# A change to a kernel

A Trainium2 kernel in raw Bass. Each change is traced through the code before it is run; then its result is given, and at the end why.

## The inputs

From the reference program:

~~~python
D_MODEL = 1024
BATCH = 1
SEQ = 256
DEPTH = 1
PLE_DIM = 256
HEAD_DIM = 64
A_Q_HEADS = 8
A_KV_HEADS = 2
A_GROUP = A_Q_HEADS // A_KV_HEADS
A_WINDOW = 128
B_HEADS = 8
B_PATTERNS = ((128, 1), (512, 4), (2048, 16))
N_HEADS_TOTAL = A_Q_HEADS + B_HEADS
A_Q = A_Q_HEADS * HEAD_DIM
A_KV = A_KV_HEADS * HEAD_DIM
B_W = B_HEADS * HEAD_DIM
D_IN = A_Q + 2 * A_KV + 3 * B_W
D_MIX = A_Q + B_W
D_FF = 2816
NUM_BUCKETS = 32
MAX_DISTANCE = 2048
BLOCK = 128
EPS = 1e-6
NEG_INF = -1e30
DEPTH_2 = 2
CTX_LEN = 256
GRID_W = 64
N_HEADS = 8
N_KV_HEADS = 2
KV_GROUP = N_HEADS // N_KV_HEADS
HEAD_DIM_2 = 128
ATTN_WIDTH = N_HEADS * HEAD_DIM_2
KV_WIDTH = N_KV_HEADS * HEAD_DIM_2
ROPE_AXIS_DIM = HEAD_DIM_2 // 2
ROPE_THETA = 10000.0
Q_BLOCK = 128
HYENA_WIDTH = D_MODEL // 2
HYENA_PROJ = 3 * HYENA_WIDTH
SHORT_CONV = 3
FILTER_EMB = 33
FILTER_BANDS = (FILTER_EMB - 1) // 2
FILTER_HIDDEN = 64
FILTER_OUT_GAIN = 0.05
DECAY_TARGET = 1e-2
FAST_DECAY_PCT = 0.3
SLOW_DECAY_PCT = 1.5
def setup_inputs(seed=0):
    out = dict(first_inputs(seed))
    for name, value in second_inputs(seed + 1).items():
        if name != "x":
            out[name + "_2"] = value
    return out
def setup_inputs(seed=0):
    import zlib
    import numpy as np
    out = dict(_drawn_inputs(seed))
    spreads = {}
    factors = {'sinks': 8.0,
     'ffn2_post_g': 3.675,
     'ple_pre_g': 4.846,
     'ctx_2': 3.844,
     'b_mod_2': 4.042,
     'q_norm_2': 8.0,
     'k_norm_2': 8.0,
     'conv_b_2': 8.0,
     'filt_freq_2': 3.848}
    for name, (base, spread) in spreads.items():
        noise = np.random.default_rng([zlib.crc32(name.encode()), seed]).standard_normal(out[name].shape)
        drawn = base * np.exp(spread * noise) if base else spread * noise
        out[name] = jnp.asarray(drawn.astype(out[name].dtype))
    for name, factor in factors.items():
        out[name] = (out[name] * factor).astype(out[name].dtype)
    return out
~~~

## The kernel

This version passes the check below. Parts that the changes do not touch are left out, as marked.

~~~python
from contextlib import ExitStack
import numpy as np
import concourse.bass as bass
from concourse import mybir
F32 = mybir.dt.float32
F32R = mybir.dt.float32r
ALU = mybir.AluOpType
ACT = mybir.ActivationFunctionType
AX = mybir.AxisListType
P = 128
D = 1024
KT = D // P
TX = 256
TB = 2 * TX
# ... lines 15 to 39 left out
def shape_tables():
# ... lines 41 to 56 left out
    row = np.repeat(np.arange(TX // 64, dtype=np.float32), 64)
    col = np.tile(np.arange(64, dtype=np.float32), TX // 64)
# ... lines 59 to 80 left out
    scale = np.full((TX, 1), 2.0 / TB)
    scale[0] = 1.0 / TB
# ... lines 83 to 87 left out
def param_rows():
    tiles = [
        [("ffn1_pre_g", 8), ("ffn1_post_g", 8), ("attn_pre_g", 8), ("attn_post_g", 8), ("ffn2_pre_g", 8),
         ("ffn2_post_g", 8), ("ple_pre_g", 8), ("ple_post_g", 8), ("b_out", 8), ("b_in", 18),
         ("norm_mix_2", 16), ("norm_final_2", 8), ("q_norm_2", 2), ("k_norm_2", 2)],
# ... lines 93 to 96 left out
    at, used = {}, []
    for g, names in enumerate(tiles):
        row = 0
        for name, rows in names:
            at[name] = (g, row, rows)
            row += rows
        used.append(row)
    return at, used
PAR_AT, PAR_USED = param_rows()
# ... lines 106 to 111 left out
for _name, _n in STAGES:
    FIRST[_name] = TOTAL
# ... lines 114 to 119 stand in the diff
    if t < 20:
        return t % 3
# ... lines 122 to 144 left out
def two_blocks_kernel(nc, d):
    with ExitStack() as ctx:
        sems = {}
        def S(name):
            if name not in sems:
                sems[name] = ctx.enter_context(nc.semaphore(name))
            return sems[name]
        K = 1024
# ... lines 153 to 155 left out
        def at(name, shape, off, dt=F32):
            assert off + 4 * int(np.prod(shape[1:])) <= slab, name
            return nc.alloc_sbuf_tensor_at(name, shape, dt, offset=base + off)
        X = at("X", [P, KT, TB], 0)
# ... lines 160 to 177 left out
        A = 144 * K
# ... lines 179 to 185 left out
        FB, TU = at("FB", [P, KT, TX], A + 8 * K), at("TU", [P, KT, TX], A + 16 * K)
# ... lines 187 to 211 left out
        YF, OUTS = at("YF", [P, KT, TX], A + 16 * K), at("OUTS", [P, 2, D], A + 24 * K)
# ... lines 213 to 217 left out
        RT = at("RT", [P, TB], 200 * K)
        PAR = at("PAR", [P, 4, P], 202 * K)
        IDENT, ONES = at("IDENT", [P, P], 204 * K), at("ONES", [P, P], 204 * K + 512)
# ... lines 221 to 226 left out
        GM = sm("GM", [P, 2, 2, 8, 2])
        HG = sm("HG", [P, 2, 8])
        SC = sm("SC", [P, 10 + 8 * 32])
        STD, RC = sm("STD", [P, 32]), sm("RC", [P, 32])
        NM, SMX, RS = sm("NM", [P, 2, 8]), sm("SMX", [P, 2, 8]), sm("RS", [P, 2, 8])
        SINK, SE = sm("SINK", [P, 2, 8]), sm("SE", [P, 2, 8])
        EPSC = sm("EPSC", [P, 2])
        PS = ctx.enter_context(nc.psum_tensor("PS", [P, 8, 512], F32))
        bias_rows = nc.dram_tensor("bias_rows", (16, 384), F32).ap()
        def par(name, first=0, n=1):
            g, row, rows = PAR_AT[name]
            return PAR[:, g, row + first:row + first + n]
        def over_tokens(ap, n):
            return ap.unsqueeze(2).broadcast_to([P, ap.shape[1], n])
        def over_tiles(ap, n):
            return ap.unsqueeze(1).broadcast_to([P, n, ap.shape[1]])
# ... lines 243 to 251 left out
        def acc(m, n):
            return PS[:, m, :] if n == TB else PS[:, m // 2, m % 2 * TX:m % 2 * TX + TX]
        def acc_ready(eng, stage, inst, m, n):
            banks = KT if n == TB else KT // 2
            b = m if n == TB else m // 2
            if b < banks - 1:
                eng.wait_ge(S("acc"), (0, 3, 6, 13)[inst] + b + 1)
            else:
# ... lines 260 to 265 stand in the diff
            dims = " ".join("abc"[:len(src.shape)])
            flat = src.rearrange(f"{dims} -> ({dims})") if len(src.shape) > 1 else src
            width = FH if g == 3 else P
            eng.dma_start(GS[row:row + rows, g, 0:width], flat.rearrange("(r n) -> r n", n=width)).then_inc(S(f"in_par{g}"), 16)
        block = ctx.enter_context(nc.Block())
        @block.sync
        def _(sp):
            def load(i, c, src, dst, half=lambda ap, t: ap[:, t * (ap.shape[1] // 2):(t + 1) * (ap.shape[1] // 2), :]):
                if c >= RING:
                    sp.wait_ge(S("lo_done"), lin(i, 3, c - RING + 1))
                for t in range(2):
                    sp.dma_start(half(dst(RAW[:, c % RING, :]), t), half(src, t)).then_inc(S(f"raw{c % RING}"), 16)
# ... lines 278 to 281 left out
            def mod_load(t):
# ... lines 283 to 292 left out
                src = d["w_mod_2"][layer][P * k:P * k + P, 2048 * r:2048 * r + 2048]
                sp.dma_start(MRAW[mod_slot(t)][:, :, :], src.rearrange("p (b n) -> p b n", b=4)).then_inc(S(f"mod_raw{mod_slot(t)}"), 16)
# ... lines 295 to 334 left out
            def filter_tables(layer):
                if layer == 0:
                    sp.wait_ge(S("mod_used"), MODS)
                for dst, src in ((FW[layer][0][:, :], d["filt_w1_2"][layer]), (ZF[layer][:, :], d["zfeat"]),
                                 (FW[layer][1][:, :], d["filt_w2_2"][layer]), (FW[layer][2][:, :], d["filt_w3_2"][layer]),
                                 (FW4[:, :], d["filt_w4_2"][layer]), (DEC[:, :, :], d["decay"].rearrange("(t p) n -> p t n", p=P))):
                    sp.dma_start(dst, src).then_inc(S("filter"), 16)
# ... lines 342 to 345 left out
            def tables(layer):
# ... lines 347 to 354 left out
                for dst, src in ((IDFT[:, :, :], d["idft"].rearrange("(t p) n -> p t n", p=P)),
                                 (ROPE[:, :, :], d["rope"]), (ROT[:, :], d["rot"])):
                    sp.dma_start(dst, src).then_inc(S("tables"), 16)
            sp.dma_start(IDENT[:, :], d["ident"]).then_inc(S("in_ident"), 16)
# ... lines 359 to 399 left out
        def _(pool):
# ... lines 401 to 408 left out
            for dst, src in ((REL[:, :], d["rel_bias"]), (ONEHOT[:, :], d["onehot"]), (MASK[:, :], d["mask"])):
                pool.dma_start(dst, src).then_inc(S("in_bias"), 16)
            pool.dma_start(SINK[:, 0, :], d["sinks"].broadcast_to([P, 8])).then_inc(S("in_sink"), 16)
            def add_squares(count, n_norm):
                pool.wait_ge(S("n_sq"), KT * (n_norm + 1))
# ... lines 414 to 421 left out
            for b in range(2):
                src = bass.AP(tensor=bias_rows.tensor, offset=8 * b * 384, ap=[[1, P], [384, 8], [1, TX]])
                pool.dma_start(BIAS[b][:, :, :], src).then_inc(S("bias_in"), 16)
            def x_update(u):
                for k in range(KT):
                    pool.wait_ge(S("xt"), KT * u + k + 1)
                    pool.tensor_tensor(X[:, k, 0:TX], X[:, k, 0:TX], TU[:, k, :], ALU.add).then_inc(S("xu"), 1)
            def ctx_over_rms(inst):
                pool.wait_ge(S("n_rtc"), inst + 1)
                for k in range(KT):
                    pool.tensor_tensor(SQ2[:, k, TX:TB], X[:, k, TX:TB], RT[:, TX:TB], ALU.mult).then_inc(S("xrc"), 1)
# ... lines 433 to 456 left out
        def _(act):
            def split_w(i, c):
# ... lines 459 to 463 left out
                act.activation(WHI[:, c % RING, :], RAW[:, c % RING, :], ACT.Copy).then_inc(S("hi_done"), 1)
            def split_h(i, inst, stage, j, hb, shi, n):
# ... lines 466 to 468 left out
                act.activation(shi[:, j % RING, :, 0:n], hb[:, bass.ds(lin(i, 6, 2 * j), 2), 0:n], ACT.Copy)\
# ... lines 470 to 473 left out
            def mod_rows():
                act.wait_ge(S("mod_used"), MODS)
                act.activation(MROW[:, :], PS[:, 7, :], ACT.Copy).then_inc(S("mod_row"), 1)
# ... lines 477 to 479 left out
            def down(stage, inst, hb, shi, n):
# ... lines 481 to 486 left out
                    if inst == 1 and j in (4, 6, 8):
                        filter_sine(0, j // 2 - 2)
# ... lines 489 to 496 stand in the diff
                    act.activation(dst(k), src(k), ACT.Square).then_inc(S("n_sq"), 1)
            def gained(name, ready):
                for k in range(KT):
                    ready(k)
                    act.activation(AHI1[:, k, :], X[:, k, 0:TX], ACT.Identity, scale=par(name, k)).then_inc(S("act_hi"), 1)
                for k in range(0, KT, 4):
                    act.activation(SQ1[:, k:k + 4, :], X[:, k:k + 4, 0:TX], ACT.Square).then_inc(S("n_sq"), 4)
            def silus1(stage, inst, pre):
                def body(i, j, c):
# ... lines 506 to 508 left out
                    if i is None and j == 0:
                        norm_std(pre, 2)
                    act.wait_ge(S("gu"), lin(i, 3, FT * inst + j + 1))
                    act.activation(GU[:, j % RING, 0, :], GU[:, j % RING, 0, :], ACT.Silu).then_inc(S("sil"), 1)
                    if inst == 0 and i is None and j == 0:
                        act.wait_ge(S("p_ev"), 1)
                        act.activation(PHI[:, :, :], P32[:, :, :], ACT.Copy).then_inc(S("p_hi"), 1)
# ... lines 516 to 528 left out
            for v, name in enumerate(("c_2", "c_ctx_2")):
                act.activation(SC[:, 10:].rearrange("p (k n) -> p k n", n=32)[:, :, v], par(name, 0, 8), ACT.Silu).then_inc(S("sc"), 1)
            split_w(None, 1)
            for inst, (pre, post) in enumerate(((0, 1), (4, 5))):
# ... lines 533 to 539 left out
                gained("attn_pre_g", lambda k: act.wait_ge(S("xu"), k + 1))
# ... lines 541 to 553 left out
                for g in range(4):
                    s = g % 2
                    act.wait_ge(S("a_nm"), g + 1)
                    for b in range(8):
                        src = SB1[s][:, b, :] if b < 4 else SB0[s][:, b - 4, :]
# ... lines 559 to 571 left out
                for part in range(2):
                    for j in (range(3), range(3, 4))[part]:
                        split_w(None, FIRST["b1_out"] + j + AHEAD)
                    squares(lambda k: FB[:, k, :], lambda k: SQ1[:, k, :], lambda k: act.wait_ge(S("f_ev"), k // 2 + 1),
                            range(4 * part, 4 * part + 4))
                norm_std(3, 2)
                gained("ffn2_pre_g", lambda k: act.wait_ge(S("xu"), KT + k + 1))
            split_w(None, FIRST["ple_proj"] + AHEAD)
            gained("ple_pre_g", lambda k: act.wait_ge(S("xu"), 2 * KT + k + 1))
            def spectrum_out(ct):
                act.wait_ge(S("s_ct"), ct + 1)
                src = PS[:, 7 if ct == 3 else 2, :].rearrange("p (h n) -> p h n", h=2)
                act.activation((KR if ct < 2 else KIZ)[:, :, ct % 2, :], src, ACT.Copy).then_inc(S("s_ev"), 1)
                if ct == 0:
                    act.activation(KRX[:, :, :], src, ACT.Copy).then_inc(S("s_ev"), 1)
            def embedded_squares(j):
                act.wait_ge(S("f_ev"), 4 + j + 1)
                act.activation(SQ1[:, 2 * j:2 * j + 2, :], FB[:, 2 * j:2 * j + 2, :], ACT.Square).then_inc(S("n_sq"), 2)
            for j in range(4):
                if j == 0:
# ... lines 592 to 594 left out
                    norm_std(6, 2)
# ... lines 596 to 604 left out
            norm_std(7, 2)
            spectrum_out(2)
            split_w(None, FIRST["ple_gate"] + 3 + AHEAD)
            def mod_tile(first, k, v):
                return MOD[:, layer, first + k, v:v + 1]
# ... lines 610 to 622 stand in the diff
                       .then_inc(S("act_hi"), 1)
                if t == 4 and layer == 0:
                    ctx_modulated(inst, which, shift)
            def ctx_modulated(inst, which, shift, ks=range(KT)):
                for k in ks:
                    act.wait_ge(S("xrc"), KT * inst + k + 1)
                    act.activation(SQ2[:, k, TX:TB], SQ2[:, k, TX:TB], ACT.Identity,
                                   scale=GM[:, layer, which, k, 1:2], bias=mod_tile(shift, k, 1)).then_inc(S("xmc"), 1)
# ... lines 631 to 633 left out
            def ctx_hi(inst, k):
                act.wait_ge(S("xmc"), KT * inst + k + 1)
                act.activation(AHI2[:, k, TX:TB], SQ2[:, k, TX:TB], ACT.Copy).then_inc(S("ctx_hi"), 1)
            for layer in range(2):
# ... lines 638 to 643 left out
                for q in range(6):
# ... lines 645 to 648 left out
                    act.activation(QKV[:, 2 * q:2 * q + 2, 0:n], ring2(q, n), ACT.Copy).then_inc(S("qkv_ev"), 1)
# ... lines 650 to 655 left out
                if layer == 1:
                    act.wait_ge(S("f_k"), 1)
                    for h in range(2):
                        act.activation(KR[:, h, :, :], PS[:, 6:8, TX * h:TX * h + TX], ACT.Copy).then_inc(S("f_kc"), 1)
                    act.activation(KRX[:, :, :], PS[:, 6, :].rearrange("p (h n) -> p h n", h=2), ACT.Copy).then_inc(S("f_kc"), 1)
                def query_pair(pair):
# ... lines 662 to 666 left out
                    act.activation(q2, q2, ACT.Identity, scale=par("q_norm_2", layer)).then_inc(S("h_gain"), 1)
                for q in range(6):
# ... lines 669 to 676 left out
                    for t in range(2):
                        m = 2 * q + t
                        act.activation(HY[:, m, 0:nt], ring2(q, nt)[:, t, :], ACT.Identity,
                                       scale=par("conv_w_2", 36 * layer + 12 + m), bias=par("conv_b_2", 12 * layer + m))\
                           .then_inc(S("hy_mid"), 1)
                    if q == 0 and layer == 1:
                        act.wait_ge(S("f_k"), 2)
                        for h in range(2):
                            act.activation(KIZ[:, h, :, :], PS[:, 6:8, TX * h:TX * h + TX], ACT.Copy).then_inc(S("f_kc"), 1)
# ... lines 686 to 692 left out
                act.activation(STD[:, 0:8 * tq], PS[:, 6, 0:8 * tq], ACT.Sqrt, bias=EPSC[:, 1:2]).then_inc(S("h_std"), 1)
                for grp in range(nt // TX):
# ... lines 695 to 698 left out
                    act.activation(VTT[:, :, :], PS[:, 0:2, :], ACT.Copy).then_inc(S("y_vt"), 1)
                units = [(0, h) for h in range(NH2)] + ([(1, h) for h in range(NH2)] if layer == 0 else [])
                u0 = 2 * NH2 * layer
                def exps(u):
# ... lines 703 to 705 left out
                    for t in range(2):
                        src = PS[:, 2 * s + t, :] if grp == 0 else PS[:, 2 * s, TX * t:TX * t + TX]
                        n = TB if grp == 0 else TX
                        col = h * tq + 2 * grp + t
                        act.activation(PB[:, s, t, 0:n], src, ACT.Exp, scale=RC[:, col:col + 1],
                                       bias=NM[:, s, t:t + 1], accum_out=SMX[:, s, t:t + 1]).then_inc(S("b_ex"), 1)
# ... lines 712 to 714 left out
                for m in range(HT):
                    act.activation(HHI[:, m, 0:nt], HY[:, 8 + m, 0:nt], ACT.Copy).then_inc(S("hh_hi"), 1)
# ... lines 717 to 729 left out
                for k in range(KT):
                    act.activation(A2HI[:, k, 0:nt], QKV[:, k, 0:nt], ACT.Copy).then_inc(S("a2_hi"), 1)
                for j in range(2):
# ... lines 733 to 736 left out
                    src = PS[:, 4 * j:4 * j + 4, 0:nt]
                    act.activation(MG[:, 4 * j:4 * j + 4, 0:nt], src, ACT.Copy).then_inc(S("oh_ev"), 1)
# ... lines 739 to 752 left out
                for k in range(KT):
                    act.wait_ge(S("merge"), 12 * layer + (9 if k < 6 else 12))
                    act.activation(AHI2[:, k, 0:nt], MG[:, k, 0:nt], ACT.Copy).then_inc(S("mg_hi"), 1)
# ... lines 756 to 776 left out
            squares(lambda k: X[:, k, 0:TX], lambda k: SQ1[:, k, :], lambda k: act.wait_ge(S("xd"), 2 * KT + k + 1))
            norm_std(12, 2)
            for t in range(2):
                act.wait_ge(S("out_tr"), 2 * t + 2)
                act.activation(OUTS[:, t, 512:], PS[:, 2 * t + 1, :], ACT.Copy).then_inc(S("out_ev1"), 1)
        @block.vector
        def _(dve):
# ... lines 784 to 796 left out
            def mod_columns():
                g, row, _ = PAR_AT["b_mod_2"]
                rows = PS[:, 5, :].rearrange("p (c b x) -> p b c x", c=4, b=4)
                dve.wait_ge(S("mod_tr"), 1)
                for layer in range(2):
                    bias = PAR[:, g, row + 48 * layer:row + 48 * layer + 48].rearrange("p (r b c) -> p r b c", r=3, b=4)
# ... lines 803 to 831 left out
            def down(stage, inst, hb, shi, slo, n):
# ... lines 833 to 840 left out
                    if inst == 1 and i is None and j == 2:
                        mod_columns()
# ... lines 843 to 848 stand in the diff
                for k in ks:
                    dve.wait_ge(S("act_hi"), KT * inst + k + 1)
# ... lines 851 to 859 stand in the diff
                if name:
                    gained_lo(inst, name, range(KT - 3, KT))
            dve.memset(GS[:, 3, :], 0.0).then_inc(S("gs_clear"), 1)
            dve.memset(SC[:, :], 0.0).then_inc(S("sc_clear"), 1)
            dve.memset(ONES[:, :], 1.0).then_inc(S("const"), 1)
            dve.memset(EPSC[:, 0:1], EPS).then_inc(S("const"), 1)
            dve.memset(EPSC[:, 1:2], EPS * DH2).then_inc(S("const"), 1)
            for n, g in enumerate((0, 2)):
# ... lines 868 to 872 left out
            def later_parameters():
                dve.wait_ge(S("tr_par"), 3)
                for n, g in enumerate((1, 3)):
# ... lines 876 to 884 left out
                dve.tensor_scalar(HG[:, 0, :], par("ffn1_post_g", 0, 8), 0.5, None, ALU.mult).then_inc(S("hg"), 1)
                dve.tensor_scalar(HG[:, 1, :], par("ffn2_post_g", 0, 8), 0.5, None, ALU.mult).then_inc(S("hg"), 1)
# ... lines 887 to 893 left out
            for inst, (pre, post) in enumerate(((0, 1), (4, 5))):
                f = f"ffn{inst + 1}"
                def hidden1(i, j, c):
                    if i is None and j == FT - 1:
                        first_hidden(inst, HB1, SHI1, SLO1, TX)
                    if i is None and j == 0:
                        split_w(i, c + AHEAD)
                        norm_row(pre, 2)
# ... lines 902 to 904 left out
                    dve.tensor_tensor(GU[:, j % RING, :, :], ring1(j), over_tiles(RT[:, 0:TX], 2), ALU.mult)\
# ... lines 906 to 916 left out
                if inst == 1:
                    dve.wait_ge(S("mod_ev"), 12)
                    for layer, w in ((0, 0), (0, 1), (1, 0), (1, 1)):
                        first, name = ((8, "norm_mix_2"), (32, "norm_ffn_2"))[w]
                        dve.scalar_tensor_tensor(out=GM[:, layer, w, :, :], in0=MOD[:, layer, first:first + 8, :], scalar=1.0,
                                                 in1=over_tokens(par(name, 8 * layer, 8), 2), op0=ALU.add, op1=ALU.mult)\
# ... lines 923 to 929 stand in the diff
                    split_w(i, c + AHEAD)
                    if i is None and j == 0:
                        norm_row(2, 2)
                    dve.wait_ge(S("pe_done"), lin(i, 3, c + 1))
                    dve.tensor_tensor(GU[:, j % RING, :, :], ring1(j), over_tiles(RT[:, 0:TX], 2), ALU.mult)\
# ... lines 935 to 937 left out
                    bias = PAR[:, g, bass.ds(lin(i, 6, row + 2 * j), 2)]
                    dve.tensor_tensor(Z[:, bass.ds(lin(i, 6, 2 * j), 2), :], GU[:, j % RING, :, :], over_tokens(bias, TX),
# ... lines 940 to 971 left out
                def normalise(g):
# ... lines 973 to 978 left out
                    dve.reciprocal(RS[:, s, :], SMX[:, s, :]).then_inc(S("a_rs"), 1)
# ... lines 980 to 1004 left out
                for j in range(4):
                    c = FIRST["b1_out"] + j
                    split_w(None, c + AHEAD)
                    dve.wait_ge(S("pe_done"), c + 1)
                    dve.tensor_tensor(FB[:, 2 * j:2 * j + 2, :], ring1(j), over_tokens(par("b_out", 2 * j, 2), TX), ALU.add)\
# ... lines 1010 to 1016 stand in the diff
                dve.tensor_tensor(FB[:, 2 * j:2 * j + 2, :], PG[:, 2 * j:2 * j + 2, :], projected(j), ALU.mult).then_inc(S("f_ev"), 1)
            dve.wait_ge(S("pe_done"), FIRST["ple_proj"] + 1)
            for j in range(4):
                c = FIRST["ple_gate"] + j
                if j == 0:
                    split_w(None, c + AHEAD)
                    split_w(None, c + 1 + AHEAD)
                    norm_row(6, 2)
# ... lines 1025 to 1029 left out
                dve.tensor_tensor(GU[:, j % RING, :, :], ringp(j), over_tiles(RT[:, 0:TX], 2), ALU.mult).then_inc(S("pg"), 1)
                if j:
                    embedded(j - 1)
# ... lines 1033 to 1048 stand in the diff
                                             in1=AHI2[:, k, 0:TX].bitcast(F32), op0=ALU.add, op1=ALU.subtract)\
# ... lines 1050 to 1059 stand in the diff
                low(KT - 1)
                if halves == 2 and layer == 0:
                    ctx_low(inst)
# ... lines 1063 to 1067 left out
            for layer in range(2):
# ... lines 1069 to 1078 left out
                def keys():
                    dve.wait_ge(S("h_std"), 2 * layer + 1)
                    for kv in range(2):
                        dve.reciprocal(HSQ[:, kv, :], HSQ[:, kv, :]).then_inc(S("h_kr"), 1)
# ... lines 1083 to 1131 left out
                dve.reciprocal(RC[:, 0:8 * tq], STD[:, 0:8 * tq]).then_inc(S("h_rc"), 1)
# ... lines 1133 to 1135 left out
                def maxima(u):
# ... lines 1137 to 1139 left out
                    src = PS[:, 2 * s:2 * s + 2, :] if grp == 0 else PS[:, 2 * s, :].rearrange("p (t n) -> p t n", t=2)
                    dve.tensor_reduce(NM[:, s, 2:4], src, AX.X, ALU.max, negate=True).then_inc(S("b_nm"), 1)
                    dve.wait_ge(S("b_nm"), 2 * (u0 + u) + 1)
                    col = h * tq + 2 * grp
                    dve.tensor_tensor(NM[:, s, 0:2], NM[:, s, 2:4], RC[:, col:col + 2], ALU.mult).then_inc(S("b_nm"), 1)
                def normalise2(u):
# ... lines 1146 to 1148 left out
                    dve.reciprocal(RS[:, s, 0:2], SMX[:, s, 0:2]).then_inc(S("b_rs"), 1)
# ... lines 1150 to 1249 left out
                def gated_update(src, m, gate, sem):
                    for v in range(nt // TX):
                        g = slice(TX * v, TX * v + TX)
                        dve.scalar_tensor_tensor(out=X[:, m, g], in0=src[:, g], scalar=MOD[:, layer, gate + m, v:v + 1],
                                                 in1=X[:, m, g], op0=ALU.mult, op1=ALU.add).then_inc(S(sem), 1)
# ... lines 1255 to 1276 left out
                for m in range(KT):
                    acc_ready(dve, f"dn{layer}", inst, m, nt)
                    gated_update(acc(m, nt), m, 40, "xd")
# ... lines 1280 to 1286 stand in the diff
                dve.tensor_copy(OUTS[:, t, 0:512], PS[:, 2 * t, :]).then_inc(S("out_ev0"), 1)
        @block.tensor
        def _(pe):
# ... lines 1290 to 1298 left out
            def by_columns(i, c, outs, hi, lo, n, k_tiles=KT, width=2 * P, ready=None, between=None):
                chunk_ready(i, c)
                if ready:
                    one_bank = n == TX and len(outs) == 2
                    for k in range(k_tiles):
                        ready(k)
                        for t, out in enumerate(outs):
# ... lines 1306 to 1315 left out
            def by_halves(c, outs, hi, lo, x_lo, ctx_lo):
                chunk_ready(None, c)
                for half, (sem, before) in enumerate((x_lo, ctx_lo)):
                    g = slice(TX * half, TX * half + TX)
                    for k in range(KT):
                        pe.wait_ge(S(sem), before + k + 1)
# ... lines 1322 to 1332 left out
            def taps(layer, t):
                if t == 0:
                    pe.wait_ge(S("f_h"), 3 * layer + 3)
                    if layer == 1:
                        pe.wait_ge(S("n_std"), 11)
# ... lines 1338 to 1343 left out
            def down(stage, inst, shi, slo, n, n_norm, squared):
                lag = 2 if n == TB else 1
                per_bank = 1 if n == TB else 2
                def body(i, j, c):
# ... lines 1348 to 1350 left out
                    for m in range(KT):
# ... lines 1352 to 1355 left out
                        if end and (m + 1) % per_bank == 0:
                            b = m // per_bank
                            last.then_inc(S("acc" if m < KT - 1 else "pe_done"), 1)
# ... lines 1359 to 1369 left out
            def mod_turn():
                pe.wait_ge(S("mod_row"), 1)
                for q in range(4):
                    last = pe.transpose(PS[:, 5, q * P:q * P + P], MROW[:, q * P:q * P + P], IDENT[:, :])
                last.then_inc(S("mod_tr"), 1)
            def modulation(*ts):
                for t in ts:
                    layer, r, k = t // MODC, t % MODC // 8, t % 8
                    at = 10 + 32 * k - 6 * layer - 2 * r
                    pe.wait_ge(S(f"mod_raw{mod_slot(t)}"), 16 * mod_turns(t))
                    for b in range(4):
                        last = pe.matmul(PS[32 * b:32 * b + 32, 7, :], SC[:, at:at + 32], MRAW[mod_slot(t)][:, b, :],
                                         start=t == 0, stop=t == MODS - 1)
                    last.then_inc(S("mod_used"), 1)
            def n_stat(n_norm):
                return 4 if n_norm in (8, 9, 10) else 2
# ... lines 1386 to 1394 stand in the diff
            def wait_k(sem, before):
                return lambda k: pe.wait_ge(S(sem), before + k + 1)
            pe.wait_ge(S("in_ident"), 16)
            pe.wait_ge(S("in_x"), 16)
            for b in range(4):
                for k in (2 * b, 2 * b + 1):
                    for t in range(2):
                        last = pe.transpose(PS[:, b, k % 2 * TX + t * P:k % 2 * TX + t * P + P], XS[:, t, k * P:k * P + P], IDENT[:, :])
                last.then_inc(S("tr_x"), 1)
            for n, g in enumerate((0, 2)):
                rows = PAR_USED[g]
                pe.wait_ge(S(f"in_par{g}"), 16 * sum(at[0] == g for at in PAR_AT.values()))
                pe.transpose(PS[:, 4 + n, 0:rows], GS[0:rows, g, :], IDENT[0:rows, 0:rows]).then_inc(S("tr_par"), 1)
            pe.wait_ge(S("const"), 3)
            def later_parameters():
                for n, g in enumerate((1, 3)):
                    rows = PAR_USED[g]
                    pe.wait_ge(S(f"in_par{g}"), 16 * sum(at[0] == g for at in PAR_AT.values()))
                    last = pe.transpose(PS[:, 1, n * P:n * P + rows], GS[0:rows, g, :], IDENT[0:rows, 0:rows])
# ... lines 1414 to 1421 left out
            def context():
                pe.wait_ge(S("in_ctx"), 16)
                pe.wait_ge(S("n_std"), 1)
# ... lines 1425 to 1433 left out
            for inst, (pre, post) in enumerate(((0, 1), (4, 5))):
                f = f"ffn{inst + 1}"
                def gate_up(i, j, c):
# ... lines 1437 to 1452 left out
                    if inst == 0 and 7 <= j < 21:
                        if j == 7:
                            pe.wait_ge(S("sc"), 2)
                        modulation(j - 7)
                    elif inst == 1 and 6 <= j < 18:
                        modulation(j + 30)
# ... lines 1459 to 1462 left out
                down(f + "_dn", inst, SHI1, SLO1, TX, post, SQ1)
                if inst == 0:
                    modulation(14)
# ... lines 1466 to 1472 stand in the diff
                    out = ring1(j)
                    by_columns(i, c, [out[:, 0, :], out[:, 1, :]], AHI1, ALO1, TX,
# ... lines 1475 to 1478 left out
                modulation(17, 18, 19)
# ... lines 1480 to 1499 left out
                def keys_first(g):
# ... lines 1501 to 1507 left out
                    for hl in range(4):
                        for a, src in enumerate((SB0[s][:, hl, :], SB1[s][:, hl, 0:P], SB1[s][:, hl, P:TX])):
                            bank, col = (3 * hl + a) // 4 + 3, (3 * hl + a) % 4 * P
# ... lines 1511 to 1527 left out
                for b in range(3):
                    for a in range(4 * b, min(4 * b + 4, 10)):
                        tile = 5 if a < 2 else 13 + a // 2
                        last = pe.transpose(PS[:, 3 + b, a % 4 * P:a % 4 * P + P], Z[:, tile, a % 2 * P:a % 2 * P + P], IDENT[:, :])
                    last.then_inc(S("vt_tr"), 1)
                for g in range(4):
                    if g < 3:
                        scores(g + 1)
                    if g:
                        if g >= 2:
                            modulation(*((26, 27, 28), (29,))[g - 2])
                        mixed(g - 1)
                    if g < 2:
                        modulation(*((20, 21, 22, 23), (24, 25))[g])
                    keys_first(g)
                modulation(30)
                mixed(3)
                for j in range(4):
# ... lines 1546 to 1548 left out
                    by_columns(None, FIRST["b1_out"] + j, [out[:, 0, :], out[:, 1, :]], AHI1, ALO1, TX,
                               ready=wait_k("act_lo", 2 * KT) if j == 0 else None,
# ... lines 1551 to 1557 stand in the diff
            pe.wait_ge(S("f_dec"), 4)
# ... lines 1559 to 1566 stand in the diff
            def spectrum_tile(ct, parts):
                if ct == 0 and 0 in parts:
                    pe.wait_ge(S("dft"), 16)
                    pe.wait_ge(S("f_dec"), 4)
                    pe.wait_ge(S("xt"), 2 * KT + 6)
                elif ct < 3 and 0 in parts:
                    pe.wait_ge(S("s_ev"), ct + 1)
                elif 0 in parts:
                    pe.wait_ge(S("f_ev"), 7)
                for a in parts:
                    r, t = a // 2, a % 2
                    last = pe.matmul(PS[:, 7 if ct == 3 else 2, :], DFT[:, r, t, ct * P:ct * P + P], HF[:, t, r, :],
                                     start=a == 0, stop=a == 3)
                if 3 in parts:
                    last.then_inc(S("s_ct"), 1)
            for j in range(4):
# ... lines 1583 to 1590 left out
                if j == 0:
                    spectrum_tile(0, range(4))
                if j == 1:
                    norm_sum_added(3, 6)
                    spectrum_tile(1, range(4))
# ... lines 1596 to 1602 stand in the diff
                def spectrum(half):
                    if half == 0:
                        pe.wait_ge(S("dft"), 32)
# ... lines 1606 to 1610 left out
                            for t in range(2):
                                last = pe.matmul(PS[:, 6 + ct % 2, :], DFT[:, r, t, ct * P:ct * P + P], HF[:, t, r, :],
                                                 start=r + t == 0, stop=r + t == 2)
# ... lines 1614 to 1620 stand in the diff
                    n = TB if layer == 0 or q >= 4 else TX
                    if q >= RING:
                        pe.wait_ge(S("qkv_ev"), 6 * layer + q - RING + 1)
# ... lines 1624 to 1635 left out
                def key_sums():
                    pe.wait_ge(S("h_sq"), 5 * layer + 1)
                    pe.wait_ge(S("f_fix"), 2 * layer + 2)
                    for kv in range(2):
                        last = pe.matmul(PS[:, 6 + kv, :], ONES[:, :], HSQ[:, kv, :], start=True, stop=True)
# ... lines 1641 to 1787 left out
                for j in range(4):
# ... lines 1789 to 1793 left out
                            last.then_inc(S("out_half"), 1)
                        norm_sums(9 + 2 * layer, nt // P, SQ2, range(4))
# ... lines 1796 to 1801 stand in the diff
                        pe.wait_ge(S("h"), lin(i, 3, FT * inst + j - RING + 1))
                    out = ring2(j, nt)
# ... lines 1804 to 1808 left out
                                   ready=wait_k("act_lo", KT * (6 + 2 * layer)) if i is None and j == 0 else None)
                steps(pe, f"gu{layer}", gate_up2)
# ... lines 1811 to 1816 stand in the diff
                    for k in range(4 * a, 4 * a + 4):
                        pe.wait_ge(S("yf"), k + 1)
                        last = pe.transpose(PS[:, 2 * t + a, k % 4 * P:k % 4 * P + P], YF[:, k, t * P:t * P + P], IDENT[:, :])
                    last.then_inc(S("out_tr"), 1)
_NAMES = ["x", "p", "rel_bias", "ffn1_pre_g", "ffn1_w_gu", "ffn1_w_down", "ffn1_post_g", "attn_pre_g", "w_in", "b_in",
          "sinks", "w_out", "b_out", "attn_post_g", "ffn2_pre_g", "ffn2_w_gu", "ffn2_w_down", "ffn2_post_g",
          "ple_pre_g", "w_ple_gate", "w_ple_proj", "ple_post_g", "c_2", "ctx_2", "c_ctx_2", "w_mod_2", "b_mod_2",
          "norm_mix_2", "w_in_2", "q_norm_2", "k_norm_2", "conv_w_2", "conv_b_2", "filt_w1_2", "filt_b1_2",
          "filt_w2_2", "filt_b2_2", "filt_w3_2", "filt_b3_2", "filt_w4_2", "filt_freq_2", "hyena_bias_2",
          "w_o_attn_2", "w_o_hyena_2", "w_out_2", "norm_ffn_2", "w_gate_up_2", "w_down_2", "norm_final_2"]
def kernel(**inputs):
# ... lines 1828 to 1836 left out
    aps["out"] = nc.dram_tensor("out_0_dram", (1, TX, D), F32, kind="ExternalOutput").ap()
# ... lines 1838 to 1840 left out
~~~

## The check

Each version is built for the chip and then run in the instruction-level simulator with its race detector on. The run must end, and the outputs must be finite and agree with the reference within bounds. A version can fail by a data race, a semaphore race, a deadlock, NaN or inf, wrong values, a read of memory that it has not written, or a refusal by the build. The simulator fills memory that was never written with NaN and refuses most reads of bytes that still belong to an earlier tile. The race detector takes semaphore waits and drains, with what follows from them, as order. Queue order serves between TensorE's matmuls and transposes, except in the row-tile case below; on another engine it does not order a compute instruction's write after an earlier compute instruction's read, whatever the distance. It also counts as data races, when nothing orders them, two engines on one PSUM bank and 32-partition quadrant, reads included; two matmuls from different row tiles of one tiling mode into one bank and quadrant; and two Pool instructions in which different Q7 cores both read or both write the same 16 partitions, the cores being counted from each operand's start partition. A wait on an engine's compute instruction covers its earlier compute instructions. Most reads of SBUF or PSUM bytes last written under another tensor's name are refused, padding included.

## Change 1, to the kernel above

~~~diff
--- before.py
+++ after.py
@@ -114,6 +114,10 @@
     TOTAL += _n
 CHUNKS = dict(STAGES)
 STAT_BANK = [0, 4, 0, 0, 0, 4, 3, 3, 6, 6, 0, 6, 6]
+ROW_BANK = {1: 4, 3: 0, 5: 4, 7: 3, 8: 6, 9: 6, 10: 6, 11: 6, 12: 6}
+CTX_BANK = {8: 5, 9: 7, 10: 7}
+ROWS_DONE = {n: i + 1 for i, n in enumerate(ROW_BANK)}
+COPIED = (1, 5)
 MODC = 24
 MODS = 2 * MODC
 def mod_slot(t):
@@ -260,6 +264,11 @@
                 eng.wait_ge(S("pe_done"), FIRST[stage] + FT // 2)
         def stat_row(n_norm, t):
             return PS[:, STAT_BANK[n_norm], 0:P * t]
+        def rms_row(n_norm):
+            return RT[:, 0:TX] if n_norm in COPIED else PS[:, ROW_BANK[n_norm], 0:TX]
+        def grouped(n_norm, t):
+            a = TX if n_norm in COPIED else 0
+            return RT[:, a:a + 32 * t]
         def load_rows(eng, name):
             g, row, rows = PAR_AT[name]
             src = d[name]
@@ -489,8 +498,15 @@
                 steps(act, stage, body, tail=2)
             def norm_std(n_norm, t):
                 act.wait_ge(S("n_ss"), n_norm + 1)
-                act.activation(RT[:, 0:P * t], stat_row(n_norm, t), ACT.Sqrt, scale=1.0 / D, bias=EPSC[:, 0:1])\
-                   .then_inc(S("n_std"), 1)
+                if n_norm in ROW_BANK:
+                    act.activation(grouped(n_norm, t), PS[:, STAT_BANK[n_norm], 0:32 * t], ACT.Sqrt, scale=1.0 / D, bias=EPSC[:, 0:1])\
+                       .then_inc(S("n_std"), 1)
+                else:
+                    act.activation(RT[:, 0:P * t], stat_row(n_norm, t), ACT.Sqrt, scale=1.0 / D, bias=EPSC[:, 0:1])\
+                       .then_inc(S("n_std"), 1)
+                if n_norm in CTX_BANK:
+                    act.wait_ge(S("n_bc"), ROWS_DONE[n_norm])
+                    act.activation(RT[:, TX:TB], PS[:, CTX_BANK[n_norm], 0:TX], ACT.Copy).then_inc(S("n_rtc"), 1)
             def squares(src, dst, ready, ks=range(KT)):
                 for k in ks:
                     ready(k)
@@ -610,13 +626,7 @@
             def modulated(n_norm, inst, which, shift, t, ready, squared=0):
                 n = P * t
                 squares(lambda k: X[:, k, 0:n], lambda k: SQ2[:, k, 0:n], ready, range(squared, KT))
-                if t == 4:
-                    act.wait_ge(S("n_ss"), n_norm + 1)
-                    for g, sem in ((0, "n_stdx"), (TX, "n_std")):
-                        act.activation(RT[:, g:g + TX], stat_row(n_norm, t)[:, g:g + TX], ACT.Sqrt, scale=1.0 / D,
-                                       bias=EPSC[:, 0:1]).then_inc(S(sem), 1)
-                else:
-                    norm_std(n_norm, t)
+                norm_std(n_norm, t)
                 for k in range(KT):
                     act.wait_ge(S("xm"), KT * inst + k + 1)
                     act.activation(AHI2[:, k, 0:TX], SQ2[:, k, 0:TX], ACT.Identity, bias=mod_tile(shift, k, 0))\
@@ -843,6 +853,13 @@
                 steps(dve, stage, body, tail=2)
             def norm_row(n_norm, t):
                 dve.wait_ge(S("n_std"), n_norm + 1)
+                if n_norm in ROW_BANK:
+                    dve.reciprocal(grouped(n_norm, t), grouped(n_norm, t)).then_inc(S("n_rt"), 1)
+                    dve.wait_ge(S("n_bc"), ROWS_DONE[n_norm])
+                    if n_norm in COPIED:
+                        dve.tensor_copy(RT[:, 0:TX], PS[:, ROW_BANK[n_norm], 0:TX]).then_inc(S("n_copy"), 1)
+                        dve.wait_ge(S("n_copy"), COPIED.index(n_norm) + 1)
+                    return
                 dve.reciprocal(RT[:, 0:P * t], RT[:, 0:P * t]).then_inc(S("n_rt"), 1)
                 dve.wait_ge(S("n_rt"), n_norm + 1)
             def gained_lo(inst, name, ks=range(KT)):
@@ -851,9 +868,9 @@
                     dve.scalar_tensor_tensor(out=ALO1[:, k, :], in0=X[:, k, 0:TX], scalar=par(name, k),
                                              in1=AHI1[:, k, :].bitcast(F32), op0=ALU.mult, op1=ALU.subtract)\
                        .then_inc(S("act_lo"), 1)
-            def branch(src, gain, inst=None, name=None):
+            def branch(src, gain, n_norm, inst=None, name=None):
                 for k in range(KT):
-                    dve.scalar_tensor_tensor(out=TU[:, k, :], in0=src(k), scalar=gain(k), in1=RT[:, 0:TX],
+                    dve.scalar_tensor_tensor(out=TU[:, k, :], in0=src(k), scalar=gain(k), in1=rms_row(n_norm),
                                              op0=ALU.mult, op1=ALU.mult).then_inc(S("xt"), 1)
                     if name and k >= 3:
                         gained_lo(inst, name, [k - 3])
@@ -923,7 +940,7 @@
                            .then_inc(S("mod_gm"), 1)
                 norm_row(post, 2)
                 dve.wait_ge(S("hg"), 2)
-                branch(lambda k: acc(k, TX), lambda k: HG[:, inst, k:k + 1], *((1, "attn_pre_g"), (4, "ple_pre_g"))[inst])
+                branch(lambda k: acc(k, TX), lambda k: HG[:, inst, k:k + 1], post, *((1, "attn_pre_g"), (4, "ple_pre_g"))[inst])
                 if inst == 1:
                     break
                 def z_tiles(i, j, c):
@@ -1010,7 +1027,7 @@
                        .then_inc(S("f_ev"), 1)
                 norm_row(3, 2)
                 dve.wait_ge(S("f_ev"), 4)
-                branch(lambda k: FB[:, k, :], lambda k: par("attn_post_g", k), 3, "ffn2_pre_g")
+                branch(lambda k: FB[:, k, :], lambda k: par("attn_post_g", k), 3, 3, "ffn2_pre_g")
             split_w(None, FIRST["ple_proj"] + AHEAD)
             def embedded(j):
                 dve.wait_ge(S("pg_sig"), j + 1)
@@ -1033,16 +1050,11 @@
             embedded(3)
             norm_row(7, 2)
             dve.wait_ge(S("f_ev"), 8)
-            branch(lambda k: FB[:, k, :], lambda k: par("ple_post_g", k))
+            branch(lambda k: FB[:, k, :], lambda k: par("ple_post_g", k), 7)
             split_w(None, FIRST["ple_gate"] + 3 + AHEAD)
             def modulated(n_norm, inst, a_inst, which, shift, t):
                 halves = t // 2
-                if halves == 1:
-                    norm_row(n_norm, t)
-                else:
-                    dve.wait_ge(S("n_stdx"), inst + 1)
-                    dve.reciprocal(RT[:, 0:TX], RT[:, 0:TX]).then_inc(S("n_rt"), 1)
-                    dve.wait_ge(S("n_rt"), n_norm + 1)
+                norm_row(n_norm, t)
                 def low(k):
                     dve.wait_ge(S("act_hi"), KT * a_inst + k + 1)
                     dve.scalar_tensor_tensor(out=ALO2[:, k, 0:TX], in0=SQ2[:, k, 0:TX], scalar=MOD[:, layer, shift + k, 0:1],
@@ -1050,10 +1062,7 @@
                        .then_inc(S("act_lo"), 1)
                 for k in range(KT):
                     dve.scalar_tensor_tensor(out=SQ2[:, k, 0:TX], in0=X[:, k, 0:TX], scalar=GM[:, layer, which, k, 0:1],
-                                             in1=RT[:, 0:TX], op0=ALU.mult, op1=ALU.mult).then_inc(S("xm"), 1)
-                    if k == 6 and halves == 2:
-                        dve.wait_ge(S("n_std"), n_norm + 1)
-                        dve.reciprocal(RT[:, TX:TB], RT[:, TX:TB]).then_inc(S("n_rtc"), 1)
+                                             in1=rms_row(n_norm), op0=ALU.mult, op1=ALU.mult).then_inc(S("xm"), 1)
                     if k >= 2:
                         low(k - 2)
                 low(KT - 2)
@@ -1280,7 +1289,7 @@
             dve.wait_ge(S("xd"), 3 * KT)
             norm_row(12, 2)
             for k in range(KT):
-                dve.scalar_tensor_tensor(out=YF[:, k, :], in0=X[:, k, 0:TX], scalar=par("norm_final_2", k), in1=RT[:, 0:TX],
+                dve.scalar_tensor_tensor(out=YF[:, k, :], in0=X[:, k, 0:TX], scalar=par("norm_final_2", k), in1=rms_row(12),
                                          op0=ALU.mult, op1=ALU.mult).then_inc(S("yf"), 1)
             for t in range(2):
                 dve.wait_ge(S("out_tr"), 2 * t + 1)
@@ -1386,9 +1395,22 @@
             def norm_sums(n_norm, t, src, ks=range(KT)):
                 for k in ks:
                     pe.wait_ge(S("n_sq"), KT * n_norm + k + 1)
-                    last = pe.matmul(stat_row(n_norm, t), ONES[:, :], src[:, k, 0:P * t], start=k == 0, stop=k == KT - 1)
+                    w = 32 * t
+                    for g in range(4):
+                        last = pe.matmul(PS[32 * g:32 * g + 32, STAT_BANK[n_norm], 0:w], ONES[:, 0:32], src[:, k, g * w:g * w + w],
+                                         start=k == 0, stop=k == KT - 1)
                     if k == KT - 1:
                         last.then_inc(S("n_ss"), 1)
+            def norm_rows(n_norm):
+                t = n_stat(n_norm)
+                w = 32 * t
+                pe.wait_ge(S("n_rt"), n_norm + 1)
+                for g in range(4):
+                    bank, col = (ROW_BANK[n_norm], g * w) if g * w < TX else (CTX_BANK[n_norm], g * w - TX)
+                    rows = slice(32 * g, 32 * g + 32)
+                    last = pe.matmul(PS[:, bank, col:col + w], IDENT[rows, 32 * g:32 * g + 1].broadcast_to([32, P]),
+                                     grouped(n_norm, t)[rows, :], start=True, stop=True)
+                last.then_inc(S("n_bc"), 1)
             def norm_sum_added(count, n_norm):
                 pe.wait_ge(S("n_pre"), 3 * count + 3)
                 pe.matmul(stat_row(n_norm, 2), ONES[:, :], SQ1[:, 0, :], start=True, stop=True).then_inc(S("n_ss"), 1)
@@ -1466,7 +1488,9 @@
                 norm_sums(post, 2, SQ1, range(6, KT))
                 if inst == 1:
                     break
-                modulation(15, 16)
+                modulation(15)
+                norm_rows(1)
+                modulation(16)
                 def project(i, j, c):
                     if j >= RING:
                         pe.wait_ge(S("zt"), lin(i, 6, 2 * (j - RING) + 1))
@@ -1551,7 +1575,9 @@
                                between=(lambda last: norm_sums(3, 2, SQ1, range(4))) if j == 3 else None)
                 modulation(31)
                 norm_sums(3, 2, SQ1, range(4, KT))
-                modulation(32, 33, 34, 35)
+                modulation(32)
+                norm_rows(3)
+                modulation(33, 34, 35)
             pe.wait_ge(S("p_lo"), 1)
             pe.wait_ge(S("gu"), 2 * FT)
             pe.wait_ge(S("mod_ev"), 12)
@@ -1559,8 +1585,10 @@
             c = FIRST["ple_proj"]
             chunk_ready(None, c)
             for m in range(KT):
+                if m == 2:
+                    norm_rows(5)
                 if m == 6:
-                    pe.wait_ge(S("n_std"), 6)
+                    pe.wait_ge(S("n_copy"), 2)
                 for k in range(2):
                     last = product(projected(m // 2)[:, m % 2, :], *weights(c, m, k, D), PHI[:, k, :], PLO[:, k, :], k == 0, k == 1)
             last.then_inc(S("pe_done"), 1)
@@ -1596,7 +1624,9 @@
             norm_sums(7, 2, SQ1, range(2, 6))
             spectrum_tile(2, range(2))
             norm_sums(7, 2, SQ1, range(6, KT))
-            spectrum_tile(2, range(2, 4))
+            spectrum_tile(2, range(2, 3))
+            norm_rows(7)
+            spectrum_tile(2, range(3, 4))
             spectrum_tile(3, range(1))
             for layer in range(2):
                 nt = TB if layer == 0 else TX
@@ -1614,7 +1644,10 @@
                     last.then_inc(S("f_k"), 1)
                 norm_sums(8 + 2 * layer, 4, SQ2, range((0, 6)[layer], KT))
                 if layer == 0:
-                    spectrum_tile(3, range(1, 4))
+                    spectrum_tile(3, range(1, 2))
+                norm_rows(8 + 2 * layer)
+                if layer == 0:
+                    spectrum_tile(3, range(2, 4))
                 beside = [lambda: network(1, 0), lambda: network(1, 1), lambda: network(1, 2), lambda: taps(1, 0),
                           lambda: taps(1, 1), lambda: spectrum(0)]
                 for q in range(6):
@@ -1796,6 +1829,7 @@
                     by_columns(None, FIRST[f"out{layer}"] + j, [out[:, 0, :], out[:, 1, :]], AHI2, ALO2, nt,
                                ready=wait_k("mg_lo", KT * layer) if j == 0 else None, between=first_tile if j == 3 else None)
                 norm_sums(9 + 2 * layer, nt // P, SQ2, range(4, KT))
+                norm_rows(9 + 2 * layer)
                 inst = 2 + layer
                 def gate_up2(i, j, c):
                     if j >= RING:
@@ -1811,6 +1845,7 @@
                 pe.wait_ge(S("h"), FT * (inst + 1))
                 down(f"dn{layer}", inst, SHI2, SLO2, nt, 10 + 2 * layer, (SQ2, SQ1)[layer])
             norm_sums(12, 2, SQ1, range(6, KT))
+            norm_rows(12)
             pe.wait_ge(S("xd"), 3 * KT)
             for t in range(2):
                 for a in range(2):
~~~

### Trace

1. Inventory, in diff order.
- Constants: `ROW_BANK`, `CTX_BANK`, `ROWS_DONE` (1→1, 3→2, 5→3, 7→4, 8→5, ... 12→9) and `COPIED = (1, 5)`.
- Helpers: `rms_row` gives RT or PSUM columns 0:256. `grouped` gives RT[:, a:a+32t], with a = 256 for norms 1 and 5.
- ACT `norm_std`: a square root over 32t columns; for norms 8, 9 and 10 it also copies `CTX_BANK` to RT[:, 256:512], with `n_rtc`.
- ACT `modulated`: the split square roots and `n_stdx` go away.
- DVE `norm_row`: a reciprocal, a wait on `n_bc`, and a copy with `n_copy` for norms 1 and 5.
- DVE `branch` and its calls, `modulated` and the final loop: in1 becomes `rms_row`.
- PE `norm_sums`: four matmuls with 32 output partitions each, in `STAT_BANK`, columns 0:32t.
- PE `norm_rows`: new, four matmuls with 32 contraction rows each, then `n_bc`.
- PE call sites: norms 1, 3, 5, 7, 8/10, 9/11 and 12. Modulation and spectrum pieces are split around them. In `ple_proj`, m == 6 waits on `n_copy` instead of `n_std`.

2. Are the grouped sums right? For norm 1, t = 2 and w = 64. Group g reads `src[:, k, 64g:64g+64]` with `ONES[:, 0:32]` and writes partitions 32g..32g+31, columns 0:64. The four groups cover tokens 0..255. For norm 8, t = 4 and w = 128, so the groups cover tokens 0..511. Every group has start at k = 0 and stop at k = 7. The clearing range is the bank times the written quadrant, as the Trainium skill's PSUM page states, so the start of group 1 leaves the bits of group 0 alone. Contraction is over all 128 partitions, so these are column tiles in disjoint quadrants and not different row tiles. The sums hold.

3. Do the norms without row banks see the new layout? `norm_sum_added(3, 6)` keeps a full `stat_row` matmul, and the else arm of `norm_std` reads that row in full. The printed call for norm 6 matches this; the other even norms (0, 2, 4) have their calls left out. The printed `norm_sums` calls have norms 1/5 through post, 3, 7, 8/10, 9/11 and 12, all keys of `ROW_BANK`.

4. Semaphore counts. `n_std` rises once in either arm of `norm_std`, so norm n gives n+1. `n_rt` rises once in either arm of `norm_row`. `norm_rows(1)` waits `n_rt` ≥ 2, and DVE then waits `n_bc` ≥ 1. `norm_rows(12)` waits `n_rt` ≥ 13, and DVE then waits `n_bc` ≥ 9. `n_copy` reaches 1 at norm 1 and 2 at norm 5, which is what PE awaits at m == 6. Both removed waits on `n_stdx` go with their increment. `n_rtc` now rises at norms 8, 9 and 10 from one engine, ACT; Pool's `n_rtc >= inst + 1` reads it. The numbers for inst come from calls left out.

5. Can norm 1 deadlock? PE ends `norm_sums(post, ...)` with `n_ss`, runs `modulation(15)`, then waits `n_rt` ≥ 2. ACT takes the square root after `n_ss` ≥ 2, and DVE inverts after `n_std` ≥ 2 and signals `n_rt`. Only then does DVE wait on `n_bc`. Nothing in that chain needs a PE instruction behind `norm_rows(1)`. At norm 5 the call stands at m == 2, and the `n_copy` wait at m == 6 stands after it. At norm 8, ACT waits `n_bc` ≥ 5 after its own `n_std` increment, so the order is also acyclic there.

6. Operand legality and data range. In `branch` for norms 1 and 5, in0 is `acc(k, TX)` in PSUM and in1 is RT in SBUF, because these norms are in `COPIED`. For norms 3 and 7, in0 is FB in SBUF and in1 is PSUM. In `modulated` and at norm 12, in0 is X and in1 is PSUM. No DVE instruction gets two PSUM tensors. The RT copy for norm 1 writes columns 0:256, while the grouped values lie at 256:320, so PE's read is not overlapped. The `n_copy` wait orders the copy before `branch` reads it.

7. Numbers in `norm_rows`. For g = 1, `IDENT[32:64, 32:33]` is 1 at row 32 and 0 elsewhere, broadcast to 128 columns. The product puts row 32 of the grouped reciprocal on all 128 output partitions. The ungrouped order is restored: norm 1 writes columns 0:64, 64:128, 128:192 and 192:256. Values are right if the writes land. IDENT, 128 × 128, is loaded before the first transpose through `in_ident`.

8. Are those four writes ordered? The lines are `rows = slice(32 * g, 32 * g + 32)` and `pe.matmul(PS[:, bank, col:col + w], IDENT[rows, ...], grouped(n_norm, t)[rows, :], start=True, stop=True)`. Both SBUF operands start at partition 0, 32, 64 and 96 for g = 0..3, with K = 32. The Trainium skill's TensorE page says that the row tile follows from the operands' start partition, and that such matmuls with different row groups run concurrently. So the four instructions are row tiles (0,0), (32,0), (64,0) and (96,0), of one tiling mode: 32 rows by 128 columns.

9. Which banks do they hit at the first call? For norm 1, w = 64 and g * w is 0, 64, 128 and 192, all below 256. All four take `ROW_BANK[1]` = 4, over partitions 0..127, hence all four quadrants. Between them there is no semaphore wait: the sole increment is `last.then_inc(S("n_bc"), 1)` after the loop. Disjoint columns do not help, since the PSUM page gives a collision per bank and quadrant, and says that two TensorE writes from different row tiles of one tiling mode into one bank and quadrant raise it. The check says that queue order between TensorE instructions does not hold across row tiles. This pair is unordered.

10. Does splitting over two banks rescue norm 8? With w = 128, g = 0 and 1 go to bank 6 and g = 2 and 3 go to bank 5. Row tiles 0 and 32 still share bank 6, and 64 and 96 share bank 5. The conflict recurs there. Norms 3, 5, 7, 11 and 12 repeat the pattern of norm 1, with all four in one bank.

11. A further place: the start flag of g = 1 clears the bits of bank 4 that g = 0 set. Each matmul is a complete group with start and stop, and nothing adds later, so no value is lost. The broadcast stationary operand steps 0 in the free dimension; dim 0 still steps one row. No page rule forbids that.

12. Weighing. Counts, layout, operand placement and progress close. The open fault is in `norm_rows`, first met at norm 1 in the first feed-forward block: four different row tiles write bank 4 in every quadrant with nothing between them. It is in the program on every schedule, and no earlier fault is visible. The values would otherwise come out right, so the forecast is that the race detector reports a PSUM conflict between two TensorE matmuls at the first `norm_rows`.

Verdict before the run: it fails with a data race (chance of passing: 7 in 100).

### Result

The version failed with a data race.

~~~text
PsumBankConflict: PSUM bank conflict (core 0): PE WRITE(PS) and the earlier PE WRITE(PS) both use PSUM bank 4, partitions 0-31, and nothing orders them: the earlier instruction is PE instruction #1723 and engine PE is only synchronized with PE instructions through #1718. PSUM collision: two Tensor Engine matmuls from different row tiles (stationary operands at SBUF partitions 0 and 32, tiling mode 32x128) write the same PSUM bank quadrant (partitions 0-127 and 0-127) without ordering. The PE array runs different row tiles of one tiling mode concurrently; on trn2 this is NRT error 1004 (PSUM_COLLISION) at 4 or more fp32 columns per matmul and silently wrong sums at 1-2 columns.
Prior Instruction I-6967 :  PE Matmult wait:S[n_rt]>=2 out=[dt.float32@PS_set+2048:[[4096, 128], [1, 64]]] in=[dt.float32@RT_139_set+256:[[512, 32], [1, 64]], dt.float32@IDENT_141_set:[[128, 32], [0, 128]]] start_tensor_calc=True stop_tensor_calc=True tile_size=(32, 128) tile_position=(0, 0) 
Current Instruction I-6968 :  PE Matmult out=[dt.float32@PS_set+2112:[[4096, 128], [1, 64]]] in=[dt.float32@RT_139_set+16640:[[512, 32], [1, 64]], dt.float32@IDENT_141_set+4128:[[128, 32], [0, 128]]] start_tensor_calc=True stop_tensor_calc=True tile_size=(32, 128) tile_position=(32, 0) 
~~~

## Trying a fix

Steps 8 to 10 found this: #1723 and the next matmul (I-6967, I-6968), row tiles (0,0) and (32,0), both write bank 4 in `norm_rows(1)`. The repair must give all four matmuls one row tile; the shared helper cures every norm.

~~~diff
--- before.py
+++ after.py
@@ -1408,7 +1408,6 @@
                 for g in range(4):
                     bank, col = (ROW_BANK[n_norm], g * w) if g * w < TX else (CTX_BANK[n_norm], g * w - TX)
-                    rows = slice(32 * g, 32 * g + 32)
-                    last = pe.matmul(PS[:, bank, col:col + w], IDENT[rows, 32 * g:32 * g + 1].broadcast_to([32, P]),
-                                     grouped(n_norm, t)[rows, :], start=True, stop=True)
+                    last = pe.matmul(PS[:, bank, col:col + w], IDENT[:, 32 * g:32 * g + 1].broadcast_to([P, P]),
+                                     grouped(n_norm, t), start=True, stop=True)
                 last.then_inc(S("n_bc"), 1)
             def norm_sum_added(count, n_norm):
~~~

All four matmuls now contract over 128 partitions from partition 0, so queue order serves. Column 32g of `IDENT` still selects row 32g; the other rows contribute zero times a finite reciprocal, since `norm_sums` fills all four quadrants. Counts, banks and columns stay. The main risk is a hidden conflict: DVE reads the row banks longer than before, and which PE writes follow in them rests partly on left-out lines. A pass is likely. Chance of passing: 85 in 100.

The patched version passed the check.

The pass confirms that full-height operands remove the conflict and that no hidden fault stops the check. It tests every call of `norm_rows`, though the patched version was not run on a chip. The patch cures the fault: the four matmuls share one row tile, and no wait is added. It gives up the 32-row contraction and the overlap of row tiles. The text before the run says that the repair must give all four matmuls one row tile, which is too strict: a semaphore wait between matmuls of different row tiles, or a separate bank for each row tile, would also remove the conflict.

## Why change 1 failed

The deciding rule is stated by the check and by the Trainium skill's PSUM page: different row tiles of one tiling mode may not write one bank and quadrant without ordering, and disjoint columns do not excuse it. Before the change the full norm row came from `ONES[:, :]`, contracted over all 128 partitions, so queue order served. A chip would be harmed: the page gives error 1004 for such writes at four or more fp32 columns.

The trace in hindsight. The forecast was right. Steps 8 and 9 decided it, and both hold. One statement in step 4 is false: the diff removes only one wait on `n_stdx`, `dve.wait_ge(S("n_stdx"), inst + 1)`; the other waits removed in the vector engine's `modulated` are on `n_rt` and `n_std`. The slip does not touch the forecast. Steps 3 and 4 left open the calls for norms 0, 2 and 4 and the inst numbers, which rest on left-out lines. The patched version keeps the grouped sums, the new waits and the zero-step identity operand, so its pass settles for the check what steps 3 and 4 left open and the operand that step 11 weighs. The recurrences in step 10 are not shown by the failing run, which stopped at norm 1; the same edit removes them.

To carry over. When a change slices a matmul's contraction into row tiles at different start partitions, list each output's bank and quadrant: unordered writes from different row tiles of one tiling mode must not share one, even at disjoint columns. Slicing the output partitions instead gives column tiles, which may share a bank.
